# A change to a kernel

A Trainium2 kernel in raw Bass. Each change is traced through the code before it is run; then its result is given, and at the end why.

## The inputs

From the reference program:

~~~python
D_MODEL = 1024
BATCH = 1
SEQ = 512
DEPTH = 2
RG_WIDTH = 1024
RG_BLOCKS = 16
RG_BLOCK_DIM = RG_WIDTH // RG_BLOCKS
CONV_WIDTH = 4
RG_C = 8.0
SB_HEADS = 8
SB_HEAD_DIM = 64
SB_WIDTH = SB_HEADS * SB_HEAD_DIM
FOX_HEADS = 8
FOX_HEAD_DIM = 64
FOX_WIDTH = FOX_HEADS * FOX_HEAD_DIM
N_BRANCHES = 3
D_FF = 2816
Q_BLOCK = 128
N_SUBLAYERS = 3
EPS = 1e-6
IN_SIZES = (RG_WIDTH, RG_WIDTH, 3 * SB_WIDTH, 3 * FOX_WIDTH, FOX_HEADS, N_BRANCHES * D_MODEL)
N_IN = sum(IN_SIZES)
kernel_name = "hybrid_rglru_stickbreak_fox_macaron_adaln"
_drawn_inputs = setup_inputs
def setup_inputs(seed: int = 0) -> dict:
    key = jax.random.key(seed)
    ks = jax.random.split(key, 32)
    f32 = jnp.float32
    L, D = DEPTH, D_MODEL
    def nrm(k, shape, fan_in, mult=1.0):
        return jax.random.normal(k, shape, f32) * (mult * fan_in ** -0.5)
    def gain(k, shape):
        return 1.0 + 0.01 * jax.random.normal(k, shape, f32)
    def small(k, shape):
        return 0.01 * jax.random.normal(k, shape, f32)
    a_c = jax.random.uniform(ks[12], (L, RG_WIDTH), f32, 0.9, 0.999)
    a = a_c ** (1.0 / RG_C)
    rg_lam = jnp.log(a) - jnp.log1p(-a)
    return {
        "x": jax.random.normal(ks[0], (BATCH, SEQ, D), f32),
        "c": jax.random.normal(ks[1], (BATCH, D), f32),
        "ffn1_norm": gain(ks[2], (L, D)),
        "ffn1_w1": nrm(ks[3], (L, D, D_FF), D),
        "ffn1_w3": nrm(ks[4], (L, D, D_FF), D),
        "ffn1_w2": nrm(ks[5], (L, D_FF, D), D_FF),
        "mix_norm": gain(ks[6], (L, D)),
        "w_in": nrm(ks[7], (L, D, N_IN), D),
        "conv_w": nrm(ks[8], (L, CONV_WIDTH, RG_WIDTH), CONV_WIDTH),
        "conv_b": small(ks[9], (L, RG_WIDTH)),
        "rg_wa": nrm(ks[10], (L, RG_BLOCKS, RG_BLOCK_DIM, RG_BLOCK_DIM), RG_BLOCK_DIM),
        "rg_ba": small(ks[11], (L, RG_WIDTH)),
        "rg_wx": nrm(ks[13], (L, RG_BLOCKS, RG_BLOCK_DIM, RG_BLOCK_DIM), RG_BLOCK_DIM),
        "rg_bx": small(ks[14], (L, RG_WIDTH)),
        "rg_lam": rg_lam,
        "fox_bf": jax.random.uniform(ks[15], (L, FOX_HEADS), f32, 2.0, 5.0),
        "merge_b": small(ks[16], (L, N_BRANCHES * D)),
        "w_rg": nrm(ks[17], (L, RG_WIDTH, D), RG_WIDTH),
        "w_sb": nrm(ks[18], (L, SB_WIDTH, D), SB_WIDTH),
        "w_fox": nrm(ks[19], (L, FOX_WIDTH, D), FOX_WIDTH),
        "w_o": nrm(ks[20], (L, D, D), D),
        "ffn2_norm": gain(ks[21], (L, D)),
        "ffn2_w1": nrm(ks[22], (L, D, D_FF), D),
        "ffn2_w3": nrm(ks[23], (L, D, D_FF), D),
        "ffn2_w2": nrm(ks[24], (L, D_FF, D), D_FF),
        "ada_w": nrm(ks[25], (L, D, N_SUBLAYERS * 3 * D), D, 0.1),
        "ada_b": small(ks[26], (L, N_SUBLAYERS * 3 * D)),
        "final_norm": gain(ks[27], (D,)),
        "final_ada_w": nrm(ks[28], (D, 2 * D), D, 0.1),
        "final_ada_b": small(ks[29], (2 * D,)),
    }
def setup_inputs(seed=0):
    import zlib
    import numpy as np
    out = dict(_drawn_inputs(seed))
    spreads = {}
    factors = {'ffn1_norm': 8.0,
     'mix_norm': 7.141,
     'rg_ba': 40.046,
     'rg_bx': 32.16,
     'merge_b': 25.251,
     'ffn2_norm': 27.759,
     'final_norm': 39.027,
     'final_ada_b': 4.052,
     'conv_b': 5.665}
    for name, (base, spread) in spreads.items():
        noise = np.random.default_rng([zlib.crc32(name.encode()), seed]).standard_normal(out[name].shape)
        drawn = base * np.exp(spread * noise) if base else spread * noise
        out[name] = __import__('jax').numpy.asarray(drawn.astype(out[name].dtype))
    for name, factor in factors.items():
        out[name] = (out[name] * factor).astype(out[name].dtype)
    return out
~~~

## The kernel

This version passes the check below. Parts that the changes do not touch are left out, as marked.

~~~python
from contextlib import ExitStack
import concourse.bass as bass
from concourse import mybir
F32 = mybir.dt.float32
F32R = mybir.dt.float32r
ALU = mybir.AluOpType
ACT = mybir.ActivationFunctionType
AX = mybir.AxisListType
P = 128
D = 1024
T = 512
DEPTH = 2
DFF = 2816
KD = D // P
KF = DFF // P
UB = 8
HEADS = 8
PAIRS = HEADS
HD = 64
TT = T // P
EPS = 1e-6
HALF = (slice(0, T // 2), slice(T // 2, T))
NEG = -(2.0 ** 100)
FFN_UNITS = 2 * KF + KF * KD // UB
U_FFN = (0, FFN_UNITS + 88)
U_RG = FFN_UNITS
U_QKV = U_RG + 2 * KD
U_MERGE = U_QKV + 3 * PAIRS
U_WO = U_MERGE + 5 * KD
UNITS = 2 * FFN_UNITS + 88
AHEAD = 3
RAW, RING = 2, 4
assert UNITS % RING == 0 and U_WO + KD == U_FFN[1]
V_NORM1, V_NORM2, V_NORM3 = 0, 8, 16
V_ADAB = 24
V_CONVW = 96
V_CONVB, V_BA, V_BX, V_LAM = 128, 136, 144, 152
V_MERGEB = 160
V_FOXB = 184
NV = 185
SB_AT = [(0, 0), (1, 0), (2, 0), (1, 384)]
FX_AT = [(1, 384), (2, 0), (1, 0), (0, 0)]
CHUNK = [(0, 512), (512, 512), (1024, 256)]
NS = 1280
INSIDE = [n for n in range(KD) if (n + 1) * KF % UB]
TILE_ENDS = len(INSIDE)
QUAD = 32
G0 = 2
class Signal:
    def __init__(self, sem, per_layer, before=0):
        self.sem, self.per_layer, self.before = sem, per_layer, before
    def at(self, l, k):
        assert k + self.before > 0
        return l * self.per_layer + k + self.before
def trunk(nc, w_units, ada_w, vecs, wf, wab, c_rows, x_in, out):
    with ExitStack() as ctx:
        def sb(name, shape, dt=F32):
            return ctx.enter_context(nc.sbuf_tensor(name, shape, dt))
        def sig(name, per_layer=0, before=0):
            return Signal(ctx.enter_context(nc.semaphore(name)), per_layer, before)
        x = sb("x", [P, KD, T])
        h_hi = sb("h_hi", [P, KD, T], F32R)
        h_lo = sb("h_lo", [P, KD, T], F32R)
# ... lines 64 to 78 left out
        one_col = sb("one_col", [P, 1])
# ... lines 80 to 91 left out
        ARENA = 110720
        sb("arena", [P, ARENA // 4])
        def at(name, offset, shape, dt=F32):
            size = 4
            for s in shape[1:]:
                size *= s
            assert offset + size <= ARENA, (name, offset + size)
            return nc.alloc_sbuf_tensor_at(name, shape, dt, offset=base + offset)
# ... lines 100 to 128 left out
        e_f = [at(f"e_f{i}", 81920 + 10240 * i, [P, NS]) for i in range(2)]
        e_lo = [at(f"e_lo{i}", 81920 + 10240 * i, [P, NS], F32R) for i in range(2)]
        e_hi = [at(f"e_hi{i}", 87040 + 10240 * i, [P, NS], F32R) for i in range(2)]
# ... lines 132 to 140 left out
        bank = [ctx.enter_context(nc.psum_tensor(f"bank{i}", [P, T], F32)) for i in range(8)]
        BS = 6
# ... lines 143 to 212 left out
        kl = sig("kl", PAIRS)
        vt_ready = sig("vt_ready", PAIRS)
        vt_done = sig("vt_done", PAIRS)
        vh = sig("vh", PAIRS)
        vl = sig("vl", PAIRS)
        v_zero = sig("v_zero", 2)
        z_done = sig("z_done", 3 * 2 * PAIRS)
        abs_ready = sig("abs_ready", 3 * HEADS)
        exp_ready = sig("exp_ready", HEADS)
        lnp_ready = sig("lnp_ready", HEADS)
        sp_ready = sig("sp_ready", 3 * HEADS)
        sph = sig("sph", HEADS)
        spl = sig("spl", HEADS)
        suf_done = sig("suf_done", 3 * 2 * PAIRS)
        w_ready = sig("w_ready", 3 * HEADS)
        eh = sig("eh", HEADS)
        el = sig("el", HEADS)
        max_ready = sig("max_ready", TT * HEADS)
        p_ready = sig("p_ready", TT * HEADS)
        rs_ready = sig("rs_ready", HEADS)
        pn_ready = sig("pn_ready", TT * HEADS)
        ph = sig("ph", 3 * HEADS)
# ... lines 235 to 245 left out
            def load_unit(l, u, idx=None):
                sp.wait_ge(unit_lo.sem, unit_lo.at(l, u - RAW + 1))
                idx = l * UNITS + u if idx is None else idx
                sp.dma_start(raw[u % RAW][:, :, :], w_units[idx]).then_inc(raw_loaded[u % RAW].sem, 16)
            def load_ada(l, a):
                sp.wait_ge(ada_done.sem, ada_done.at(l, a - 1))
                sp.dma_start(ada[a % 2][:, :], ada_w[l * 72 + a + 16]).then_inc(ada_loaded[a % 2].sem, 16)
# ... lines 253 to 290 left out
        def _(gp):
            def const(i, fn):
                if i:
                    gp.wait_ge(consts.sem, i)
                fn().then_inc(consts.sem, 1)
# ... lines 296 to 306 left out
            def lo(l, u):
                gp.wait_ge(unit_hi.sem, unit_hi.at(l, u + 1))
                s = u % RING
                nc.gpsimd.tensor_tensor(w_lo[s][:, :, :], raw[u % RAW][:, :, :], w_hi[s][:, :, :].bitcast(F32),
                                        ALU.subtract).then_inc(unit_lo.sem, 1)
            def wab_lo_part(l, c):
                gp.wait_ge(wabh.sem, wabh.at(l, c + 1))
                nc.gpsimd.tensor_tensor(wab_lo[c % 2][:, :, :], wab_raw[:, c, :, :],
                                        wab_hi[c % 2][:, :, :].bitcast(F32), ALU.subtract).then_inc(wabl.sem, 1)
            with gp.Fori(0, DEPTH) as l:
                for u in range(UNITS):
# ... lines 318 to 323 left out
        def _(act):
            A = nc.scalar.activation
            def tick(l, u):
                n = u + AHEAD
                slot = n % RAW
                act.wait_ge(raw_loaded[slot].sem, raw_loaded[slot].at(l, 16 * (n // RAW + 1)))
                if n >= RING:
                    act.wait_ge(unit_done.sem, unit_done.at(l, n - RING + 1))
                A(w_hi[n % RING][:, :, :], raw[slot][:, :, :], ACT.Copy).then_inc(unit_hi.sem, 1)
            def square(l, m, n, cols=slice(0, T)):
                if n >= 3:
                    act.wait_ge(sqsum_ready.sem, sqsum_ready.at(l, 8 * m + n - 2))
                A((tmp[n % 2] if n else sqsum)[:, cols], x[:, n, cols], ACT.Square).then_inc(sq_ready.sem, 1)
            def norm(l, m, h):
                act.wait_ge(sumsq.sem, sumsq.at(l, 2 * m + h + 1))
                A(rstd[:, HALF[h]], bank[BS][:, HALF[h]], ACT.Ln, bias=eps_col[:, 0:1], scale=1.0 / D)\
                    .then_inc(ln_ready.sem, 1)
                act.wait_ge(ln_ready.sem, ln_ready.at(l, 2 * m + h + 1))
                A(rstd[:, HALF[h]], rstd[:, HALF[h]], ACT.Exp, scale=-0.5).then_inc(rstd_ready.sem, 1)
# ... lines 343 to 389 left out
            def g_round(l, s, f):
                act.wait_ge(g_ready.sem, g_ready.at(l, s * KF + f + 1))
                A(g_hi[:, f, :], tmp[2 + f % 2][:, :], ACT.Copy).then_inc(gh_ready.sem, 1)
            def rg_1(l, c):
                u = U_RG + 2 * c
                if c % 2:
                    tick(l, u)
                act.wait_ge(unit_done.sem, unit_done.at(l, u + 1))
                if c >= 2:
                    act.wait_ge(ix_ready.sem, ix_ready.at(l, c - 1))
                A(xa[c % 2][:, :], bank[2 * (c % 2)][:, :], ACT.Identity, bias=vec[:, V_CONVB + c:V_CONVB + c + 1],
                  scale=vec[:, V_CONVW + 24 + c:V_CONVW + 25 + c]).then_inc(xa0_ready.sem, 1)
                if c == 0:
                    act.wait_ge(wab_loaded.sem, wab_loaded.at(l, 16))
                if c >= 2:
                    act.wait_ge(gates_done.sem, gates_done.at(l, c - 1))
                A(wab_hi[c % 2][:, :, :], wab_raw[:, c, :, :], ACT.Copy).then_inc(wabh.sem, 1)
                tick(l, u + 1)
                act.wait_ge(unit_done.sem, unit_done.at(l, u + 2))
                if c >= 4:
                    act.wait_ge(yal.sem, yal.at(l, c - 3))
                A(gel[c % 4][:, :], bank[2 * (c % 2) + 1][:, :], ACT.Gelu_apprx_tanh).then_inc(gelu_ready.sem, 1)
            def rg_2(l, c0, nxt):
                both = (c0, c0 + 1)
                tick(l, U_RG + 2 * c0 + 4)
                nc.scalar.preload_act_table_set("sigmoid_and_others")
                for c in both:
                    s, b = c % 2, 4 + 2 * (c % 2)
                    act.wait_ge(gates_done.sem, gates_done.at(l, c + 1))
                    if c >= 2:
                        act.wait_ge(scan_ready.sem, scan_ready.at(l, c - 1))
                    A(gr[s][:, :], bank[b][:, :], ACT.Sigmoid, bias=vec[:, V_BA + c:V_BA + c + 1])\
                        .then_inc(r_ready.sem, 1)
                    A(gi[s][:, :], bank[b + 1][:, :], ACT.Sigmoid, bias=vec[:, V_BX + c:V_BX + c + 1])\
                        .then_inc(i_ready.sem, 1)
                for c in both:
                    if c == 0:
                        act.wait_ge(sp_set.sem, sp_set.at(l, 2))
                    act.wait_ge(r_ready.sem, r_ready.at(l, c + 1))
                    if c >= 2:
                        act.wait_ge(ya_ready.sem, ya_ready.at(l, c - 1))
                    A(gt[c % 2][:, :], gr[c % 2][:, :], ACT.Tanh, scale=pos_sp[:, c:c + 1]).then_inc(t_ready.sem, 1)
                nc.scalar.preload_act_table_set("natural_log_exp_and_others")
                for c in both:
                    act.wait_ge(t_ready.sem, t_ready.at(l, c + 1))
                    A(gr[c % 2][:, :], gr[c % 2][:, :], ACT.Exp, scale=neg_sp[:, c:c + 1]).then_inc(a_ready.sem, 1)
                if c0 == 0:
                    act.wait_ge(fx_step.sem, fx_step.at(l, 1))
                    A(fx_b[:, :], fx_a[:, :], ACT.Abs).then_inc(fx_act.sem, 1)
                    act.wait_ge(fx_act.sem, fx_act.at(l, 1))
                    A(fx_b[:, :], fx_b[:, :], ACT.Exp, scale=-1.0).then_inc(fx_act.sem, 1)
                    act.wait_ge(fx_act.sem, fx_act.at(l, 2))
                    A(fx_b[:, :], fx_b[:, :], ACT.Ln, bias=one_col[0:HEADS, 0:1]).then_inc(fx_act.sem, 1)
                nc.scalar.preload_act_table_set("sqrt_and_others")
                for c in both:
                    act.wait_ge(s_ready.sem, s_ready.at(l, c + 1))
                    A(gt[c % 2][:, :], gt[c % 2][:, :], ACT.Sqrt).then_inc(sqrt_ready.sem, 1)
                nc.scalar.preload_act_table_set(nxt)
            def q_round(l, p):
                u = U_QKV + 3 * p
                if p:
                    tick(l, u)
                act.wait_ge(unit_done.sem, unit_done.at(l, u + 1))
                if p:
                    act.wait_ge(z_done.sem, z_done.at(l, 6 * p))
                A(q_hi[:, :], bank[QKV_BANK(p, 0)][:, :], ACT.Copy, scale=HD ** -0.5).then_inc(qh.sem, 1)
            def k_round(l, p):
                u = U_QKV + 3 * p + 1
                tick(l, u)
                act.wait_ge(unit_done.sem, unit_done.at(l, u + 1))
                A(k_hi[:, :], bank[QKV_BANK(p, 1)][:, :], ACT.Copy).then_inc(kh.sem, 1)
            def v_copy(l, p):
                u = U_QKV + 3 * p + 2
                tick(l, u)
                act.wait_ge(unit_done.sem, unit_done.at(l, u + 1))
                if p:
                    act.wait_ge(vt_done.sem, vt_done.at(l, p))
                A(vt[:, :], bank[QKV_BANK(p, 2)][:, :], ACT.Copy).then_inc(vt_ready.sem, 1)
            def v_round(l, p):
                act.wait_ge(vt_done.sem, vt_done.at(l, p + 1))
                if p:
                    act.wait_ge(pv_head.sem, pv_head.at(l, 2 * p))
                if p == 0:
                    act.wait_ge(v_zero.sem, v_zero.at(l, 1))
                src = bank[7][:, :].rearrange("p (j e d) -> p j e d", j=TT, e=2)
                for e in range(2):
                    i = A(v_hi[:, :, e * (P + HD):e * (P + HD) + HD], src[:, :, e, :], ACT.Copy)
                i.then_inc(vh.sem, 1)
            def sb_1(l, p, e):
                n = 2 * p + e
                if n >= 2:
                    act.wait_ge(pv_head.sem, pv_head.at(l, n - 1))
                for c, (o, w) in enumerate(CHUNK):
                    act.wait_ge(z_done.sem, z_done.at(l, 3 * n + c + 1))
                    A(e_f[e][:, o:o + w], bank[ZB[e][c]][:, 0:w], ACT.Abs).then_inc(abs_ready.sem, 1)
                act.wait_ge(abs_ready.sem, abs_ready.at(l, 3 * n + 3))
                A(e_f[e][:, :], e_f[e][:, :], ACT.Exp, scale=-1.0).then_inc(exp_ready.sem, 1)
                act.wait_ge(exp_ready.sem, exp_ready.at(l, n + 1))
                A(e_f[e][:, :], e_f[e][:, :], ACT.Ln, bias=one_col[:, 0:1]).then_inc(lnp_ready.sem, 1)
            def sb_2(l, p, e):
                n = 2 * p + e
                for c, (o, w) in enumerate(CHUNK):
                    act.wait_ge(suf_done.sem, suf_done.at(l, 3 * n + 3))
                    A(e_f[e][:, o:o + w], bank[ZB[e][c]][:, 0:w], ACT.Exp).then_inc(w_ready.sem, 1)
            def fx_1(l, p, e):
                n = 2 * (p - 4) + e
                act.wait_ge(max_ready.sem, max_ready.at(l, TT * n + TT))
                for i in range(TT):
                    b, o = FX_AT[i]
                    A(e_f[e][:, 512 * b + o:512 * b + o + P * (i + 1)], bank[ZB[e][b]][:, o:o + P * (i + 1)], ACT.Exp,
                      bias=negmax[:, e, i:i + 1], accum_out=psums[:, e, i:i + 1]).then_inc(p_ready.sem, 1)
            def fx_2(l, p, e):
                n = 2 * (p - 4) + e
                act.wait_ge(suf_done.sem, suf_done.at(l, 6 * p + 3 * e + 3))
                for c, (o, w) in enumerate(CHUNK):
                    A(e_hi[e][:, o:o + w], bank[ZB[e][c]][:, 0:w], ACT.Copy).then_inc(ph.sem, 1)
            def y_round(l, p):
                act.wait_ge(pv_head.sem, pv_head.at(l, 2 * p + 2))
                if p == 0:
                    act.wait_ge(yal.sem, yal.at(l, KD))
                A(yb_hi[:, p, :], bank[7][:, :], ACT.Copy).then_inc(ybh.sem, 1)
            def merge(l, n):
                u = U_MERGE + 5 * n
                for g in range(3):
# ... lines 514 to 517 left out
                    A(sg[g][:, :], bank[g][:, :], ACT.Sigmoid,
                      bias=vec[:, V_MERGEB + 8 * g + n:V_MERGEB + 8 * g + n + 1]).then_inc(sg_ready.sem, 1)
                tick(l, u + 3)
                tick(l, u + 4)
# ... lines 522 to 603 left out
            for h in range(2):
                if h:
                    norm(DEPTH, -1, 1)
                for k in range(KD):
                    act.wait_ge(xr_ready.sem, xr_ready.at(DEPTH, 8 * h + k + 1))
                    t = fin[k // 2][:, k % 2, HALF[h]]
                    A(t, t, ACT.Identity, bias=mod[:, k:k + 1], scale=nscale[:, 0, k:k + 1]).then_inc(fin_ready.sem, 1)
        @block.vector
        def _(dve):
            V = nc.vector
            def ada_tile(l, a):
                col = (a + 16) % 72
                dve.wait_ge(ada_loaded[a % 2].sem, ada_loaded[a % 2].at(l, 16 * (a // 2 + 1)))
                V.tensor_tensor_reduce(ada[a % 2][:, :], ada[a % 2][:, :], c_act[:, :], 1.0, 0.0, ALU.mult, ALU.add,
                                       mod[:, col:col + 1]).then_inc(ada_done.sem, 1)
            def mod_bias(l, a1, c0, c1):
                dve.wait_ge(ada_done.sem, ada_done.at(l, a1))
                V.tensor_tensor(mod[:, c0:c1], mod[:, c0:c1], vec[:, V_ADAB + c0:V_ADAB + c1],
                                ALU.add).then_inc(mod_set.sem, 1)
            def scale_col(l, k, vnorm, group):
                dve.wait_ge(mod_set.sem, mod_set.at(l, k))
                V.scalar_tensor_tensor(out=nscale[:, group, :], in0=mod[:, 24 * group + 8:24 * group + 16], scalar=1.0,
                                       in1=vec[:, vnorm:vnorm + 8], op0=ALU.add,
                                       op1=ALU.mult).then_inc(nscale_set.sem, 1)
            def gate_col(l, s, group, half):
                V.tensor_scalar(gatec[:, :], mod[:, 24 * group + 16:24 * group + 24], 1.0, half, ALU.add,
                                ALU.mult).then_inc(gate_set.sem, 1)
                dve.wait_ge(gate_set.sem, gate_set.at(l, s + 1))
            def square_add(l, m, n, cols=slice(0, T), h=0):
                if n == 0:
                    return
                dve.wait_ge(sq_ready.sem, sq_ready.at(l, 9 * m + n + h + 1))
                if n > 1:
                    dve.wait_ge(sqsum_ready.sem, sqsum_ready.at(l, 8 * m + n + h - 1))
                V.tensor_tensor(sqsum[:, cols], sqsum[:, cols], tmp[n % 2][:, cols],
                                ALU.add).then_inc(sqsum_ready.sem, 1)
            def h_tiles(l, m, h):
                dve.wait_ge(rstd_ready.sem, rstd_ready.at(l, 2 * m + h + 1))
                j0 = 16 * (m + 1) + 8 * h
                def rest(k):
                    dve.wait_ge(hf_ready.sem, hf_ready.at(l, j0 + k + 1))
                    V.tensor_tensor(h_lo[:, k, HALF[h]], tmp[2 + k % 2][:, HALF[h]],
                                    h_hi[:, k, HALF[h]].bitcast(F32), ALU.subtract).then_inc(hl_ready.sem, 1)
                for k in range(KD):
                    if k >= 2:
# ... lines 649 to 653 left out
                rest(KD - 1)
            def x_add(bnk, n, cols=slice(0, T)):
                V.scalar_tensor_tensor(out=x[:, n, cols], in0=bnk[:, cols], scalar=gatec[:, n:n + 1], in1=x[:, n, cols],
                                       op0=ALU.mult, op1=ALU.add).then_inc(x_ready.sem, 1)
            def ffn(l, s):
                u0 = U_FFN[s]
                tiles = (lambda u: [u] if u < 56 else []) if s == 0 else (
                    lambda u: [56 + u - 6] if 6 <= u < 22 else [])
                def gl(f):
                    dve.wait_ge(gh_ready.sem, gh_ready.at(l, s * KF + f + 1))
                    V.tensor_tensor(g_lo[:, f, :], tmp[2 + f % 2][:, :], g_hi[:, f, :].bitcast(F32),
                                    ALU.subtract).then_inc(gl_ready.sem, 1)
                for f in range(KF):
                    for u in (2 * f, 2 * f + 1):
# ... lines 668 to 709 left out
            def rg_1(l, c):
                s = c % 2
                dve.wait_ge(xa0_ready.sem, xa0_ready.at(l, c + 1))
                for j in range(3):
                    if j:
                        dve.wait_ge(conv.sem, conv.at(l, 3 * c + j))
                    V.scalar_tensor_tensor(out=xa[s][:, 3 - j:T], in0=bank[2 * s][:, 0:T - 3 + j],
                                           scalar=vec[:, V_CONVW + 8 * j + c:V_CONVW + 8 * j + c + 1],
                                           in1=xa[s][:, 3 - j:T], op0=ALU.mult, op1=ALU.add).then_inc(conv.sem, 1)
                dve.wait_ge(conv.sem, conv.at(l, 3 * c + 3))
                if c >= 2:
                    dve.wait_ge(gates_done.sem, gates_done.at(l, c - 1))
                V.tensor_copy(xa_hi[s][:, :], xa[s][:, :]).then_inc(xah.sem, 1)
                dve.wait_ge(xah.sem, xah.at(l, c + 1))
                V.tensor_tensor(xa_lo[s][:, :], xa[s][:, :], xa_hi[s][:, :].bitcast(F32),
                                ALU.subtract).then_inc(xal.sem, 1)
            def rg_2(l, c0):
                both = (c0, c0 + 1)
                for c in both:
                    dve.wait_ge(i_ready.sem, i_ready.at(l, c + 1))
                    V.tensor_tensor(gi[c % 2][:, :], gi[c % 2][:, :], xa[c % 2][:, :], ALU.mult)\
                        .then_inc(ix_ready.sem, 1)
                for c in both:
                    s = c % 2
                    dve.wait_ge(a_ready.sem, a_ready.at(l, c + 1))
                    V.tensor_tensor(asq[s][:, :], gr[s][:, :], gr[s][:, :], ALU.mult).then_inc(asq_ready.sem, 1)
                    dve.wait_ge(asq_ready.sem, asq_ready.at(l, c + 1))
                    V.scalar_tensor_tensor(out=gt[s][:, :], in0=asq[s][:, :], scalar=1.0, in1=gt[s][:, :], op0=ALU.add,
                                           op1=ALU.mult).then_inc(s_ready.sem, 1)
                for c in both:
                    s, g = c % 2, c % 4
                    dve.wait_ge(ix_ready.sem, ix_ready.at(l, c + 1))
                    dve.wait_ge(sqrt_ready.sem, sqrt_ready.at(l, c + 1))
                    V.tensor_tensor(gi[s][:, :], gt[s][:, :], gi[s][:, :], ALU.mult).then_inc(u_ready.sem, 1)
                    dve.wait_ge(u_ready.sem, u_ready.at(l, c + 1))
                    V.tensor_tensor_scan(gt[s][:, :], gr[s][:, :], gi[s][:, :], 0.0, ALU.mult, ALU.add)\
                        .then_inc(scan_ready.sem, 1)
                    dve.wait_ge(scan_ready.sem, scan_ready.at(l, c + 1))
                    dve.wait_ge(gelu_ready.sem, gelu_ready.at(l, c + 1))
                    V.tensor_tensor(gel[g][:, :], gel[g][:, :], gt[s][:, :], ALU.mult).then_inc(ya_ready.sem, 1)
                    dve.wait_ge(ya_ready.sem, ya_ready.at(l, c + 1))
                    V.tensor_copy(ya_hi[:, c, :], gel[g][:, :]).then_inc(yah.sem, 1)
                    dve.wait_ge(yah.sem, yah.at(l, c + 1))
                    V.tensor_tensor(ya_lo[:, c, :], gel[g][:, :], ya_hi[:, c, :].bitcast(F32),
                                    ALU.subtract).then_inc(yal.sem, 1)
            def softplus_lambda(l):
                n = [0]
                def step(i):
                    i.then_inc(sp_step.sem, 1)
                    n[0] += 1
                    dve.wait_ge(sp_step.sem, sp_step.at(l, n[0]))
# ... lines 761 to 776 left out
                V.scalar_tensor_tensor(out=spc[:, 0, :], in0=spc[:, 4, :], scalar=2.0, in1=spc[:, 5, :],
                                       op0=ALU.mult, op1=ALU.add).then_inc(sp_exp.sem, 1)
                dve.wait_ge(sp_exp.sem, sp_exp.at(l, 2))
                V.tensor_scalar(neg_sp[:, :], spc[:, 0, :], -8.0, None, ALU.mult).then_inc(sp_set.sem, 1)
                V.tensor_scalar(pos_sp[:, :], spc[:, 0, :], 8.0, None, ALU.mult).then_inc(sp_set.sem, 1)
            def forget_1(l):
                dve.wait_ge(foxf_done.sem, foxf_done.at(l, 1))
                b = vec[0:HEADS, V_FOXB:V_FOXB + 1]
                V.tensor_scalar(fx_a[:, :], bank[7][0:HEADS, :], b, None, ALU.add).then_inc(fx_step.sem, 1)
            def forget_2(l):
                dve.wait_ge(fx_act.sem, fx_act.at(l, 1))
                V.memset(decay[:, :].bitcast(F32), 0.0).then_inc(nch.sem, 1)
                V.tensor_scalar(fx_a[:, :], fx_a[:, :], -1.0, 0.0, ALU.mult, ALU.max).then_inc(fx_step.sem, 1)
                dve.wait_ge(fx_step.sem, fx_step.at(l, 2))
                dve.wait_ge(fx_act.sem, fx_act.at(l, 3))
                V.tensor_tensor_scan(fx_c[:, :], fx_a[:, :], fx_b[:, :], 0.0, ALU.add, ALU.add)\
                    .then_inc(fx_step.sem, 1)
                dve.wait_ge(fx_step.sem, fx_step.at(l, 3))
                dve.wait_ge(nch.sem, nch.at(l, 1))
                V.tensor_copy(decay[0:HEADS, :], fx_c[:, :]).then_inc(nch.sem, 1)
                dve.wait_ge(nch.sem, nch.at(l, 2))
                V.tensor_tensor(decay[QUAD:QUAD + HEADS, :], fx_c[:, :], decay[0:HEADS, :].bitcast(F32),
                                ALU.subtract).then_inc(ncl.sem, 1)
            def q_rest(l, p):
                dve.wait_ge(qh.sem, qh.at(l, p + 1))
                V.scalar_tensor_tensor(out=q_lo[:, :], in0=bank[QKV_BANK(p, 0)][:, :], scalar=HD ** -0.5,
                                       in1=q_hi[:, :].bitcast(F32), op0=ALU.mult,
                                       op1=ALU.subtract).then_inc(ql.sem, 1)
            def k_rest(l, p):
                dve.wait_ge(kh.sem, kh.at(l, p + 1))
                V.tensor_tensor(k_lo[:, :], bank[QKV_BANK(p, 1)][:, :], k_hi[:, :].bitcast(F32),
                                ALU.subtract).then_inc(kl.sem, 1)
            def v_rest(l, p):
                if p == 0:
                    dve.wait_ge(v_zero.sem, v_zero.at(l, 2))
                dve.wait_ge(vh.sem, vh.at(l, p + 1))
                src = bank[7][:, :].rearrange("p (j e d) -> p j e d", j=TT, e=2)
                for e in range(2):
                    o = e * (P + HD)
                    i = V.tensor_tensor(v_lo[:, :, o:o + HD], src[:, :, e, :], v_hi[:, :, o:o + HD].bitcast(F32),
                                        ALU.subtract)
                i.then_inc(vl.sem, 1)
            def sb_softplus(l, p, e):
                n = 2 * p + e
                dve.wait_ge(lnp_ready.sem, lnp_ready.at(l, n + 1))
                for c, (o, w) in enumerate(CHUNK):
                    V.scalar_tensor_tensor(out=e_f[e][:, o:o + w], in0=bank[ZB[e][c]][:, 0:w], scalar=0.0,
                                           in1=e_f[e][:, o:o + w], op0=ALU.max,
                                           op1=ALU.add).then_inc(sp_ready.sem, 1)
                dve.wait_ge(sp_ready.sem, sp_ready.at(l, 3 * n + 3))
                V.tensor_copy(e_hi[e][:, :], e_f[e][:, :]).then_inc(sph.sem, 1)
                dve.wait_ge(sph.sem, sph.at(l, n + 1))
                V.tensor_tensor(e_lo[e][:, :], e_f[e][:, :], e_hi[e][:, :].bitcast(F32),
                                ALU.subtract).then_inc(spl.sem, 1)
            def sb_split(l, p, e):
                n = 2 * p + e
                dve.wait_ge(w_ready.sem, w_ready.at(l, 3 * n + 3))
                V.tensor_copy(e_hi[e][:, :], e_f[e][:, :]).then_inc(eh.sem, 1)
                dve.wait_ge(eh.sem, eh.at(l, n + 1))
                V.tensor_tensor(e_lo[e][:, :], e_f[e][:, :], e_hi[e][:, :].bitcast(F32),
                                ALU.subtract).then_inc(el.sem, 1)
            def fx_max(l, p, e):
                n = 2 * (p - 4) + e
                dve.wait_ge(pv_head.sem, pv_head.at(l, 2 * p + e - 1))
                dve.wait_ge(z_done.sem, z_done.at(l, 6 * p + 3 * e + 3))
                for i in range(TT):
                    b, o = FX_AT[i]
                    V.tensor_reduce(negmax[:, e, i:i + 1], bank[ZB[e][b]][:, o:o + P * (i + 1)], AX.X, ALU.max,
                                    negate=True).then_inc(max_ready.sem, 1)
            def fx_norm(l, p, e):
                n = 2 * (p - 4) + e
                dve.wait_ge(p_ready.sem, p_ready.at(l, TT * n + TT))
                V.reciprocal(rsums[:, e, :], psums[:, e, :]).then_inc(rs_ready.sem, 1)
                dve.wait_ge(rs_ready.sem, rs_ready.at(l, n + 1))
                for i in range(TT):
                    b, o = FX_AT[i]
                    t = e_f[e][:, 512 * b + o:512 * b + o + P * (i + 1)]
                    V.tensor_scalar(t, t, rsums[:, e, i:i + 1], None, ALU.mult).then_inc(pn_ready.sem, 1)
            def fx_split(l, p, e):
                n = 2 * (p - 4) + e
                for c, (o, w) in enumerate(CHUNK):
                    dve.wait_ge(ph.sem, ph.at(l, 3 * n + c + 1))
                    V.tensor_tensor(e_lo[e][:, o:o + w], bank[ZB[e][c]][:, 0:w], e_hi[e][:, o:o + w].bitcast(F32),
                                    ALU.subtract).then_inc(pl.sem, 1)
            def y_rest(l, p):
                dve.wait_ge(ybh.sem, ybh.at(l, p + 1))
                V.tensor_tensor(yb_lo[:, p, :], bank[7][:, :], yb_hi[:, p, :].bitcast(F32),
                                ALU.subtract).then_inc(ybl.sem, 1)
            def merge(l, n):
                u = U_MERGE + 5 * n
                m0 = 5 * n
# ... lines 868 to 875 left out
                dve.wait_ge(mx_step.sem, mx_step.at(l, m0 + 2))
                V.tensor_tensor(mx[:, :], mx[:, :], sg[1][:, :], ALU.add).then_inc(mx_step.sem, 1)
                dve.wait_ge(mx_step.sem, mx_step.at(l, m0 + 4))
                V.tensor_tensor(mx[:, :], mx[:, :], sg[2][:, :], ALU.add).then_inc(mx_step.sem, 1)
                dve.wait_ge(mxh.sem, mxh.at(l, n + 1))
                V.tensor_tensor(mx_lo[:, n, :], mx[:, :], mx_hi[:, n, :].bitcast(F32),
                                ALU.subtract).then_inc(mxl.sem, 1)
            V.memset(eps_col[:, :], EPS).then_inc(consts_v.sem, 1)
            V.memset(one_col[:, :], 1.0).then_inc(consts_v.sem, 1)
            dve.wait_ge(silu_c.sem, 1)
            dve.wait_ge(vec_loaded.sem, 16)
            def ada_tile_0(a):
                g, i = divmod(a, G0)
                dve.wait_ge(ada0_loaded[g].sem, 16)
                V.tensor_tensor_reduce(ada0[g][:, i, :], ada0[g][:, i, :], c_act[:, :], 1.0, 0.0, ALU.mult, ALU.add,
                                       mod[:, a:a + 1]).then_inc(ada_done.sem, 1)
# ... lines 892 to 901 left out
            with dve.Fori(0, DEPTH) as l:
# ... lines 903 to 907 left out
                dve.wait_ge(wfh.sem, wfh.at(l, 1))
                V.tensor_tensor(wf_lo[:, :, :], wf_raw[:, :, :], wf_hi[:, :, :].bitcast(F32),
                                ALU.subtract).then_inc(wfl.sem, 1)
                softplus_lambda(l)
                for c in range(0, KD, 2):
                    rg_1(l, c)
                    rg_1(l, c + 1)
                    if c == 0:
                        forget_1(l)
                    rg_2(l, c)
                    if c == 0:
                        forget_2(l)
                q_rest(l, 0)
                k_rest(l, 0)
                V.memset(v_hi[:, :, :].bitcast(F32), 0.0).then_inc(v_zero.sem, 1)
                V.memset(v_lo[:, :, :].bitcast(F32), 0.0).then_inc(v_zero.sem, 1)
                for p in range(PAIRS):
                    if p < 4:
                        v_rest(l, p)
                        sb_softplus(l, p, 0)
                        sb_softplus(l, p, 1)
# ... lines 929 to 963 left out
        def _(pe):
            def mm3(o, wh, wl, xh, xl, start, stop):
                nc.tensor.matmul(o, wh, xh, start=start, stop=False, skip_group_check=True)
                nc.tensor.matmul(o, wh, xl, start=False, stop=False, skip_group_check=True)
                return nc.tensor.matmul(o, wl, xh, start=False, stop=stop, skip_group_check=True)
            def unit(l, u, bnk, hi, lo):
                s = u % RING
                pe.wait_ge(unit_lo.sem, unit_lo.at(l, u + 1))
                for k in range(KD):
                    i = mm3(bnk, w_hi[s][:, k, :], w_lo[s][:, k, :], hi[:, k, :], lo[:, k, :], k == 0, k == KD - 1)
                i.then_inc(unit_done.sem, 1)
            def pair(l, u, b0, b1, hi, lo, ready=None):
                pe.wait_ge(unit_lo.sem, unit_lo.at(l, u + 2))
                for k in range(KD):
                    if ready:
                        pe.wait_ge(ready.sem, ready.at(l, k + 1))
                    for j, b in ((0, b0), (1, b1)):
                        s = (u + j) % RING
                        i = mm3(bank[b][:, :], w_hi[s][:, k, :], w_lo[s][:, k, :], hi[:, k, :], lo[:, k, :], k == 0,
                                k == KD - 1)
                        if k == KD - 1:
                            i.then_inc(unit_done.sem, 1)
# ... lines 986 to 1009 left out
            def sum_squares(l, m, h):
                pe.wait_ge(sqsum_ready.sem, sqsum_ready.at(l, 8 * m + 7 + h))
                if h:
                    pe.wait_ge(ln_ready.sem, ln_ready.at(l, 2 * m + 1))
                nc.tensor.matmul(bank[BS][:, HALF[h]], ones_r[:, :].bitcast(F32), sqsum[:, HALF[h]], start=h == 0,
                                 stop=True, skip_group_check=True).then_inc(sumsq.sem, 1)
# ... lines 1016 to 1052 left out
            def gates(l, c):
                pe.wait_ge(xal.sem, xal.at(l, c + 1))
                pe.wait_ge(wabl.sem, wabl.at(l, c + 1))
                if c == 1:
                    pe.wait_ge(fx_step.sem, fx_step.at(l, 1))
                if c >= 2:
                    pe.wait_ge(i_ready.sem, i_ready.at(l, c - 1))
                for j in range(2):
                    i = mm3(bank[4 + 2 * (c % 2) + j][:, :], wab_hi[c % 2][:, j, :], wab_lo[c % 2][:, j, :],
                            xa_hi[c % 2][:, :], xa_lo[c % 2][:, :], True, True)
                i.then_inc(gates_done.sem, 1)
            def scores(l, p, e):
# ... lines 1065 to 1073 left out
                    pe.wait_ge(ql.sem, ql.at(l, p + 1))
                    pe.wait_ge(kl.sem, kl.at(l, p + 1))
                if p == 4 and e == 0:
                    pe.wait_ge(ncl.sem, ncl.at(l, 1))
                if p >= 1:
                    if p <= 4:
                        pe.wait_ge(w_ready.sem, w_ready.at(l, 3 * (n - 2) + 3))
                    else:
                        pe.wait_ge(pl.sem, pl.at(l, 3 * (n - 8 - 2) + 3))
                order = [0, 1, 3, 2] if p < 4 else [3, 2, 0, 1]
                for i in order:
                    b, o = (SB_AT if p < 4 else FX_AT)[i]
                    begins = o == 0
                    if p < 4:
                        w = T - P * i
                        dst = bank[ZB[e][b]][:, o:o + w]
                        mm3(dst, k_hi[r, P * i:P * i + P], k_lo[r, P * i:P * i + P], q_hi[r, P * i:T],
                            q_lo[r, P * i:T], begins, False)
                        last = nc.tensor.matmul(dst[:, 0:P], ident_r[:, :], mask_sb[:, :], start=False, stop=False,
# ... lines 1093 to 1097 left out
                        mm3(dst, q_hi[r, P * i:P * i + P], q_lo[r, P * i:P * i + P], k_hi[r, 0:w], k_lo[r, 0:w],
                            begins, False)
                        nc.tensor.matmul(dst, pick[:, h:h + 1].to_broadcast([P, P]), decay[:, 0:w], start=False,
                                         stop=False, skip_group_check=True)
                        last = nc.tensor.matmul(dst[:, P * i:w], ident_r[:, :], mask_fx[:, :], start=False,
                                                stop=False, skip_group_check=True)
                    if (b == 0) or (b == 2) or o == 384:
                        last.then_inc(z_done.sem, 1)
            def suffix(l, p, e):
                pe.wait_ge(spl.sem, spl.at(l, 2 * p + e + 1))
                for i in (0, 1, 3, 2):
                    b, o = SB_AT[i]
                    for j in range(i, TT):
                        bj, oj = SB_AT[j]
                        w = T - P * j
                        dst = bank[ZB[e][b]][:, o + P * (j - i):o + P * (j - i) + w]
                        for src in (e_hi[e], e_lo[e]):
                            last = nc.tensor.matmul(dst, (ntri_r if i == j else nones_r)[:, :],
                                                    src[:, 512 * bj + oj:512 * bj + oj + w], start=False,
                                                    stop=False, skip_group_check=True)
                    if i != 1:
                        last.then_inc(suf_done.sem, 1)
            def turn(l, p, e):
                pe.wait_ge(pn_ready.sem, pn_ready.at(l, TT * (2 * (p - 4) + e) + TT))
                for j in (0, 1, 3, 2):
                    b, o = SB_AT[j]
                    for i in range(j, TT):
                        bi, oi = FX_AT[i]
                        src = 512 * bi + oi + P * j
                        last = nc.tensor.transpose(bank[ZB[e][b]][:, o + P * (i - j):o + P * (i - j) + P],
                                                   e_f[e][:, src:src + P], ident[:, :])
                    if j != 1:
                        last.then_inc(suf_done.sem, 1)
            def values(l, p, e):
                if e == 0:
# ... lines 1133 to 1144 left out
            def turn_v(l, p):
                pe.wait_ge(vt_ready.sem, vt_ready.at(l, p + 1))
                if p:
                    pe.wait_ge(ybl.sem, ybl.at(l, p))
                for j in range(TT):
                    i = nc.tensor.transpose(bank[7][:, P * j:P * j + P], vt[:, P * j:P * j + P], ident[:, :])
                i.then_inc(vt_done.sem, 1)
            def qkv(l, p, j):
                if p == 0:
                    if j == 1:
                        pe.wait_ge(gelu_ready.sem, gelu_ready.at(l, KD - 1))
                    else:
                        pe.wait_ge(conv.sem, conv.at(l, 3 * (KD - 1 + j // 2)))
                else:
                    pe.wait_ge((vt_ready, ql, kl)[j].sem, (vt_ready, ql, kl)[j].at(l, p + (0 if j == 0 else 1)))
                unit(l, U_QKV + 3 * p + j, bank[QKV_BANK(p, j)][:, :], h_hi, h_lo)
            pe.wait_ge(consts_v.sem, 10)
            sum_squares(0, -1, 0)
            with pe.Fori(0, DEPTH) as l:
# ... lines 1164 to 1182 left out
                qkv(l, 0, 2)
                for p in range(PAIRS):
                    nxt = p + 1 < PAIRS
                    middle = suffix if p < 4 else turn
                    scores(l, p, 0)
                    scores(l, p, 1)
                    turn_v(l, p)
                    if nxt:
                        qkv(l, p + 1, 0)
                    middle(l, p, 0)
                    middle(l, p, 1)
                    if nxt:
                        qkv(l, p + 1, 1)
                    values(l, p, 0)
                    values(l, p, 1)
                    if nxt:
                        qkv(l, p + 1, 2)
                pe.wait_ge(pl.sem, pl.at(l, 3 * HEADS))
                for n in range(KD):
                    u = U_MERGE + 5 * n
                    for g in range(3):
                        if n:
                            pe.wait_ge(sg_ready.sem, sg_ready.at(l, 3 * n - 2 + g))
                        unit(l, u + g, bank[g][:, :], h_hi, h_lo)
                    if n == 0:
                        pe.wait_ge(yal.sem, yal.at(l, KD))
                    if n:
                        pe.wait_ge(mx_step.sem, mx_step.at(l, 5 * n))
                    unit(l, u + 3, bank[3][:, :], ya_hi, ya_lo)
                    if n == 0:
                        pe.wait_ge(ybl.sem, ybl.at(l, PAIRS))
                    s = (u + 4) % RING
                    pe.wait_ge(unit_lo.sem, unit_lo.at(l, u + 5))
# ... lines 1216 to 1237 left out
ZB = [(4, 5, 6), (1, 2, 3)]
def QKV_BANK(p, j):
    return j if p == 0 else 0
def WO_BANK(n):
    return n % 4
# ... lines 1243 to 1245 left out
    def cols(w):
        k, n = w.shape
        return w.reshape(k // P, P, n // P, P).transpose(2, 1, 0, 3)
# ... lines 1249 to 1251 left out
        def ffn(u, w1, w3, w2):
            units[u:u + 2 * KF:2] = cols(w1)
            units[u + 1:u + 2 * KF:2] = cols(w3)
            d = cols(w2).transpose(0, 2, 1, 3).reshape(-1, UB, P, P)
            units[u + 2 * KF:u + FFN_UNITS] = d.transpose(0, 2, 1, 3)
# ... lines 1257 to 1274 left out
    def rows(w):
        return w.T.reshape(-1, P, w.shape[0])
    ada_w = np.concatenate([rows(g["ada_w"][l]) for l in range(DEPTH)] + [rows(g["final_ada_w"])])
    vecs = np.zeros((DEPTH + 1, P, NV), np.float32)
    def put(l, c, v):
        v = v.reshape(-1, P).T
        vecs[l, :, c:c + v.shape[1]] = v
# ... lines 1282 to 1301 left out
def kernel(**inputs):
    import numpy as np
    import concourse.bacc as bacc
    from concourse.bass_utils import run_bass_kernel_spmd
    nc = bacc.Bacc("TRN2", target_bir_lowering=False, num_devices=1)
    arrays = {k: np.ascontiguousarray(v) for k, v in _layout(inputs).items()}
    args = {k: nc.dram_tensor(k, v.shape, mybir.dt.from_np(v.dtype), kind="ExternalInput").ap()
            for k, v in arrays.items()}
    y = nc.dram_tensor("y", (KD, P, T), F32, kind="ExternalOutput").ap()
    trunk(nc, out=y, **args)
    r = run_bass_kernel_spmd(nc, [arrays], core_ids=[0])
    return np.ascontiguousarray(r.results[0]["y"].reshape(D, T).T).reshape(1, T, D)
~~~

## The check

Each version is built for the chip and then run in the instruction-level simulator with its race detector on. The run must end, and the outputs must be finite and agree with the reference within bounds. A version can fail by a data race, a semaphore race, a deadlock, NaN or inf, wrong values, a read of memory that it has not written, or a refusal by the build. The simulator fills memory that was never written with NaN and refuses most reads of bytes that still belong to an earlier tile.

## Change 1, to the kernel above

~~~diff
--- before.py
+++ after.py
@@ -42,6 +42,8 @@
 FX_AT = [(1, 384), (2, 0), (1, 0), (0, 0)]
 CHUNK = [(0, 512), (512, 512), (1024, 256)]
 NS = 1280
+SB_ORDER = (1, 2, 0)
+PART = [slice(512, NS), slice(0, 512)]
 INSIDE = [n for n in range(KD) if (n + 1) * KF % UB]
 TILE_ENDS = len(INSIDE)
 QUAD = 32
@@ -51,7 +53,7 @@
         self.sem, self.per_layer, self.before = sem, per_layer, before
     def at(self, l, k):
         assert k + self.before > 0
-        return l * self.per_layer + k + self.before
+        return l * self.per_layer + (k + self.before)
 def trunk(nc, w_units, ada_w, vecs, wf, wab, c_rows, x_in, out):
     with ExitStack() as ctx:
         def sb(name, shape, dt=F32):
@@ -219,10 +221,8 @@
         z_done = sig("z_done", 3 * 2 * PAIRS)
         abs_ready = sig("abs_ready", 3 * HEADS)
         exp_ready = sig("exp_ready", HEADS)
-        lnp_ready = sig("lnp_ready", HEADS)
-        sp_ready = sig("sp_ready", 3 * HEADS)
-        sph = sig("sph", HEADS)
-        spl = sig("spl", HEADS)
+        lnp_ready = sig("lnp_ready", 2 * HEADS)
+        softplus = sig("softplus", 7 * HEADS)
         suf_done = sig("suf_done", 3 * 2 * PAIRS)
         w_ready = sig("w_ready", 3 * HEADS)
         eh = sig("eh", HEADS)
@@ -479,17 +479,20 @@
                 n = 2 * p + e
                 if n >= 2:
                     act.wait_ge(pv_head.sem, pv_head.at(l, n - 1))
-                for c, (o, w) in enumerate(CHUNK):
-                    act.wait_ge(z_done.sem, z_done.at(l, 3 * n + c + 1))
+                for i, c in enumerate(SB_ORDER):
+                    o, w = CHUNK[c]
+                    act.wait_ge(z_done.sem, z_done.at(l, 3 * n + i + 1))
                     A(e_f[e][:, o:o + w], bank[ZB[e][c]][:, 0:w], ACT.Abs).then_inc(abs_ready.sem, 1)
                 act.wait_ge(abs_ready.sem, abs_ready.at(l, 3 * n + 3))
                 A(e_f[e][:, :], e_f[e][:, :], ACT.Exp, scale=-1.0).then_inc(exp_ready.sem, 1)
                 act.wait_ge(exp_ready.sem, exp_ready.at(l, n + 1))
-                A(e_f[e][:, :], e_f[e][:, :], ACT.Ln, bias=one_col[:, 0:1]).then_inc(lnp_ready.sem, 1)
+                for part in PART:
+                    A(e_f[e][:, part], e_f[e][:, part], ACT.Ln, bias=one_col[:, 0:1]).then_inc(lnp_ready.sem, 1)
             def sb_2(l, p, e):
                 n = 2 * p + e
-                for c, (o, w) in enumerate(CHUNK):
-                    act.wait_ge(suf_done.sem, suf_done.at(l, 3 * n + 3))
+                for i, c in enumerate((2, 1, 0)):
+                    o, w = CHUNK[c]
+                    act.wait_ge(suf_done.sem, suf_done.at(l, 3 * n + i + 1))
                     A(e_f[e][:, o:o + w], bank[ZB[e][c]][:, 0:w], ACT.Exp).then_inc(w_ready.sem, 1)
             def fx_1(l, p, e):
                 n = 2 * (p - 4) + e
@@ -818,16 +821,19 @@
                 i.then_inc(vl.sem, 1)
             def sb_softplus(l, p, e):
                 n = 2 * p + e
-                dve.wait_ge(lnp_ready.sem, lnp_ready.at(l, n + 1))
-                for c, (o, w) in enumerate(CHUNK):
-                    V.scalar_tensor_tensor(out=e_f[e][:, o:o + w], in0=bank[ZB[e][c]][:, 0:w], scalar=0.0,
-                                           in1=e_f[e][:, o:o + w], op0=ALU.max,
-                                           op1=ALU.add).then_inc(sp_ready.sem, 1)
-                dve.wait_ge(sp_ready.sem, sp_ready.at(l, 3 * n + 3))
-                V.tensor_copy(e_hi[e][:, :], e_f[e][:, :]).then_inc(sph.sem, 1)
-                dve.wait_ge(sph.sem, sph.at(l, n + 1))
-                V.tensor_tensor(e_lo[e][:, :], e_f[e][:, :], e_hi[e][:, :].bitcast(F32),
-                                ALU.subtract).then_inc(spl.sem, 1)
+                for h, part in enumerate(PART):
+                    dve.wait_ge(lnp_ready.sem, lnp_ready.at(l, 2 * n + h + 1))
+                    for c in ((1, 2), (0,))[h]:
+                        o, w = CHUNK[c]
+                        V.scalar_tensor_tensor(out=e_f[e][:, o:o + w], in0=bank[ZB[e][c]][:, 0:w], scalar=0.0,
+                                               in1=e_f[e][:, o:o + w], op0=ALU.max,
+                                               op1=ALU.add).then_inc(softplus.sem, 1)
+                    done = 7 * n + (2, 5)[h]
+                    dve.wait_ge(softplus.sem, softplus.at(l, done))
+                    V.tensor_copy(e_hi[e][:, part], e_f[e][:, part]).then_inc(softplus.sem, 1)
+                    dve.wait_ge(softplus.sem, softplus.at(l, done + 1))
+                    V.tensor_tensor(e_lo[e][:, part], e_f[e][:, part], e_hi[e][:, part].bitcast(F32),
+                                    ALU.subtract).then_inc(softplus.sem, 1)
             def sb_split(l, p, e):
                 n = 2 * p + e
                 dve.wait_ge(w_ready.sem, w_ready.at(l, 3 * n + 3))
@@ -854,8 +860,8 @@
                     V.tensor_scalar(t, t, rsums[:, e, i:i + 1], None, ALU.mult).then_inc(pn_ready.sem, 1)
             def fx_split(l, p, e):
                 n = 2 * (p - 4) + e
+                dve.wait_ge(ph.sem, ph.at(l, 3 * n + 3))
                 for c, (o, w) in enumerate(CHUNK):
-                    dve.wait_ge(ph.sem, ph.at(l, 3 * n + c + 1))
                     V.tensor_tensor(e_lo[e][:, o:o + w], bank[ZB[e][c]][:, 0:w], e_hi[e][:, o:o + w].bitcast(F32),
                                     ALU.subtract).then_inc(pl.sem, 1)
             def y_rest(l, p):
@@ -914,9 +920,9 @@
                     rg_1(l, c + 1)
                     if c == 0:
                         forget_1(l)
+                    if c == 2:
+                        forget_2(l)
                     rg_2(l, c)
-                    if c == 0:
-                        forget_2(l)
                 q_rest(l, 0)
                 k_rest(l, 0)
                 V.memset(v_hi[:, :, :].bitcast(F32), 0.0).then_inc(v_zero.sem, 1)
@@ -1080,7 +1086,7 @@
                         pe.wait_ge(w_ready.sem, w_ready.at(l, 3 * (n - 2) + 3))
                     else:
                         pe.wait_ge(pl.sem, pl.at(l, 3 * (n - 8 - 2) + 3))
-                order = [0, 1, 3, 2] if p < 4 else [3, 2, 0, 1]
+                order = [1, 3, 2, 0] if p < 4 else [3, 2, 0, 1]
                 for i in order:
                     b, o = (SB_AT if p < 4 else FX_AT)[i]
                     begins = o == 0
@@ -1104,9 +1110,12 @@
                     if (b == 0) or (b == 2) or o == 384:
                         last.then_inc(z_done.sem, 1)
             def suffix(l, p, e):
-                pe.wait_ge(spl.sem, spl.at(l, 2 * p + e + 1))
-                for i in (0, 1, 3, 2):
+                for i in (3, 2, 1, 0):
                     b, o = SB_AT[i]
+                    if i == 3:
+                        pe.wait_ge(softplus.sem, softplus.at(l, 7 * (2 * p + e) + 4))
+                    if i == 0:
+                        pe.wait_ge(softplus.sem, softplus.at(l, 7 * (2 * p + e) + 7))
                     for j in range(i, TT):
                         bj, oj = SB_AT[j]
                         w = T - P * j
@@ -1115,7 +1124,7 @@
                             last = nc.tensor.matmul(dst, (ntri_r if i == j else nones_r)[:, :],
                                                     src[:, 512 * bj + oj:512 * bj + oj + w], start=False,
                                                     stop=False, skip_group_check=True)
-                    if i != 1:
+                    if i != 3:
                         last.then_inc(suf_done.sem, 1)
             def turn(l, p, e):
                 pe.wait_ge(pn_ready.sem, pn_ready.at(l, TT * (2 * (p - 4) + e) + TT))
@@ -1189,6 +1198,8 @@
                     turn_v(l, p)
                     if nxt:
                         qkv(l, p + 1, 0)
+                    else:
+                        unit(l, U_MERGE, bank[0][:, :], h_hi, h_lo)
                     middle(l, p, 0)
                     middle(l, p, 1)
                     if nxt:
@@ -1203,7 +1214,8 @@
                     for g in range(3):
                         if n:
                             pe.wait_ge(sg_ready.sem, sg_ready.at(l, 3 * n - 2 + g))
-                        unit(l, u + g, bank[g][:, :], h_hi, h_lo)
+                        if n or g:
+                            unit(l, u + g, bank[g][:, :], h_hi, h_lo)
                     if n == 0:
                         pe.wait_ge(yal.sem, yal.at(l, KD))
                     if n:
~~~

### Trace

1. The diff, hunk by hunk.
 - New constants `SB_ORDER = (1, 2, 0)` and `PART = [slice(512, NS), slice(0, 512)]`.
 - `at`: a parenthesis only.
 - Semaphores: `lnp_ready` goes to 2*HEADS; `sp_ready`, `sph` and `spl` are replaced by `softplus`, 7*HEADS.
 - `sb_1` (ACT): Abs chunks in order 1, 2, 0; Ln in two parts of `e_f`.
 - `sb_2` (ACT): chunks in order 2, 1, 0, each waiting for its own `suf_done` count instead of 3n+3.
 - `sb_softplus` (DVE): two parts, seven increments.
 - `fx_split`: one wait on `ph` before the loop.
 - `forget_2` (DVE) moves from after `rg_2(0)` to before `rg_2(2)`.
 - `scores` (PE): order [1, 3, 2, 0] for p < 4.
 - `suffix` (PE): order (3, 2, 1, 0), two waits, increments unless i == 3.
 - The PE loop: the first merge unit, into bank 0, is issued at p = 7; the merge loop skips it.

2. `at`. `l * self.per_layer + (k + self.before)` is the same integer as before. Nothing changes.

3. Does the new `scores` order still start and signal each bank correctly? `SB_AT` gives i=1 (1,0), i=3 (1,384), i=2 (2,0), i=0 (0,0). The `begins` flag falls on i=1, 2 and 0, each the first matmul group of its bank; i=3 follows i=1 in bank slot 1, columns 384 to 512. Increments: i=3 has o == 384, so count 1 means chunk 1 is complete; i=2 gives count 2 for chunk 2; i=0 gives count 3 for chunk 0. `SB_ORDER` reads 1, 2, 0 at 3n+1, 3n+2, 3n+3, which matches. Lines 1065 to 1073 are left out; the printed waits all stand before the loop.

4. The Ln split. n runs 0 to 7 (p < 4), two increments each, 16 per layer, equal to 2*HEADS. Ln of 512:1280 is followed by Ln of 0:512, both after `exp_ready` n+1, which covers the whole row. DVE may work on 512:1280 while ACT still does 0:512; those byte ranges are disjoint. Reuse of `e_f[e]` is covered by `pv_head.at(l, n - 1)` on ACT, and DVE inherits that through `lnp_ready`.

5. The `softplus` count for n = 0. Chunks 1 and 2 give 1 and 2; done = 2; copy gives 3; the subtract waits for 3 and gives 4. Chunk 0 gives 5; done = 5; copy gives 6; subtract gives 7. For n = 7 the last is 56 = 7*HEADS. Could a different increment meet one of the waits? All seven come from DVE, whose queue the Trainium skill calls strict FIFO (PSUM page), so each count names one instruction. The operands are the old ones with narrower columns; in the STT only one tensor input is in PSUM.

6. Does `suffix` read only what is ready? With `e` columns 512*bj+oj: i=3 reads 896:1024; i=2 reads 1024:1280 and 896:1024; i=1 reads 512:896, 1024:1280 and 896:1024. All lie in PART[0], ready at 7n+4. i=0 also reads 0:512, behind 7n+7. Destination banks are slots 1 and 2 for i=3, 2, 1; DVE finished reading them at count 2, and its chunk 0 read is in slot 0, another bank. The inputs and PSUM are in order.

7. `suf_done`: i=2 gives 3n+1 (slot 2 complete), i=1 gives 3n+2 (slot 1 complete, since i=3 went earlier), i=0 gives 3n+3. `sb_2` reads bank slots 2, 1, 0 at those counts, so its PSUM reads are ordered behind the writes of each bank.

8. Is the SBUF destination of `sb_2` free at those counts? It writes `A(e_f[e][:, o:o + w], ...)`. The declarations are `e_f` at `81920 + 10240 * i, [P, NS]` and `e_lo` at `81920 + 10240 * i, [P, NS], F32R`: the same offset and size, 5120 bytes per partition. For e = 0 both occupy 81920 to 87040; `e_hi` begins at 87040. So `e_f[e]` and `e_lo[e]` are the same bytes.

9. Run n = 0. After i=2 the PE raises `suf_done` to 1. ACT then passes `suf_done.at(l, 3 * n + 0 + 1)` and writes `e_f[0]` columns 1024:1280, arena bytes 86016 to 87040. The PE meanwhile goes on to i=1: for j=2, `SB_AT[2]` = (2, 0), w = 256, and `src` = `e_lo[e]` gives columns 1024:1280, the very same bytes. i=0, j=2 reads them again, and it must first wait for softplus count 7.

10. Could anything order that ACT write after those PE reads? ACT's only wait for chunk 2 is count 3n+1, posted by i=2, before i=1 and i=0. `sb_2` waits on no other semaphore in its printed body. Earlier ACT waits concern scores and earlier heads, not the i=1 or i=0 matmuls of this suffix. Chunk 1 has the same problem: at 3n+2 it writes 512:1024 while i=0 reads `e_lo` 512:896 (j=1) and 896:1024 (j=3). The previous wait of 3n+3 on each chunk was exactly the guard for this aliasing, and the diff removed it for two chunks. The overlap occurs for every n from 0 to 7 and both layers.

11. Remaining places. `fx_split`: 3n+3 is stronger than the former per-chunk counts, and ACT supplies it without needing `pl` of the same head.

12. `forget_2`: its waits are `fx_act` 1 and 3 and its own steps. ACT posts `fx_act` in `rg_2(l, 0, ...)` after `fx_step` 1 from `forget_1`. DVE reaches the new place after `rg_2(0)`, `rg_1(2)` and `rg_1(3)`, none of which needs `fx_step` 2. `ncl` is needed only at p == 4. No cycle appears.

13. Early merge unit at p = 7: bank 0 was last written by `qkv(l, 7, 2)` and read by `v_copy`; `turn_v(l, 7)` has waited for `vt_ready` 8 beforehand. ZB holds slots 1 to 6 and values go to bank 7, so bank 0 is free. Its weights are rounded by the tick of U_QKV + 21, the `q_round` of p = 7. The unit order, and so the `unit_done` count, is unchanged. The interiors of `values` and `merge` are partly left out and do not bear on step 9.

14. Weighing. No deadlock or build refusal shows in the printed lines. The certain fault is the unordered ACT write to `e_f` against PE reads of `e_lo` on the same bytes, first met in the first stick-breaking head of layer 0. Wrong values could follow from it, but the race detector sees two accesses to the same SBUF bytes with no order, so a data race is forecast to be reported first.

Verdict before the run: it fails with a data race (chance of passing: 3 in 100).

### Result

The version read memory that it had not written, or went out of bounds.

~~~text
RuntimeError: Attempt to read data for sbuf tensor e_lo0_106 (id: 101) accessed memory that's potentially conflicting with
  - e_f0_104 (line 101, 
~~~

## Trying a fix

Steps 8 to 10 found it: the refused read of `e_lo0` is the suffix's, over bytes that `sb_2` has already rewritten as `e_f0`. The message is cut after line 101. Both early chunks need count 3n+3, so one wait before the loop suffices; the chunk order stays.

~~~diff
--- before.py
+++ after.py
@@ -491,7 +491,7 @@
             def sb_2(l, p, e):
                 n = 2 * p + e
-                for i, c in enumerate((2, 1, 0)):
+                act.wait_ge(suf_done.sem, suf_done.at(l, 3 * n + 3))
+                for c in (2, 1, 0):
                     o, w = CHUNK[c]
-                    act.wait_ge(suf_done.sem, suf_done.at(l, 3 * n + i + 1))
                     A(e_f[e][:, o:o + w], bank[ZB[e][c]][:, 0:w], ACT.Exp).then_inc(w_ready.sem, 1)
             def fx_1(l, p, e):
~~~

Count 3n+3 is posted by the last matmul of i=0, after every suffix read of `e_lo[e]`, so no `e_f[e]` write can overtake one. Counts per layer stay equal and no cycle arises, since the suffix needs only `softplus`. The remaining risk is a hidden fault: the half-row handover, where `e_lo` and `e_f` hold different columns of the same bytes, the moved `forget_2`, or the early merge unit, whose consumers are partly left out. Chance of passing: 84 in 100.

The patched version passed the check.

The run confirms that one wait for 3n+3 removes the refusal; the patched version was not run on a chip. It does not show which of the suffix's reads was refused. The patch cures the fault without excess order: i=0 reads columns of both chunk 1 and chunk 2. It gives up the overlap of `sb_2` with the suffix, and the order (2, 1, 0) stays without an early start. No hunk was tested alone.

## Why change 1 failed

What decides is ownership of bytes, not of PSUM banks. The counts 3n+1 and 3n+2 say that a bank is complete; they do not say that the PE has finished reading the SBUF operands, which later groups read again. By the check's rule, most reads under one name of bytes last written under the other are refused. Before the change, the wait for 3n+3 on each chunk protected them.

A chip could be harmed: its engines are ordered only by semaphores, as the Trainium skill's architecture page states, so late matmuls could take weights w in place of the low part of softplus (not run).

The trace in hindsight. Steps 8 to 10 reached the cause. The error is in step 14, which says "the race detector sees two accesses to the same SBUF bytes with no order, so a data race is forecast to be reported first". It assumed without checking that the race report comes before the ownership check. The check's stated rule is that the simulator "refuses most reads of bytes that still belong to an earlier tile", and step 8 had already given the bytes two names. In step 9, i=0 stands behind softplus count 7 while ACT needs only count 3n+1, so the write can well land before the read.

Step 13 holds: the `turn_v` wait it cites, `vt_ready` 8, covers `v_copy`, the waits of `qkv` on `ql` and `kl` cover the earlier readers of bank 0, and the patched version keeps the early merge unit and passes.

To carry over. When a change splits one wait into earlier ones before writes to a buffer, list every read of those bytes, under each name they have, that comes after the earlier count, and find what orders it before the write; where the names differ, this simulator may report the conflict as a refused read and not as a race.
